# A change to a kernel

A Trainium2 kernel in raw Bass. Each change is traced through the code before it is run; then its result is given, and at the end why.

## The inputs

From the reference program:

~~~python
D_MODEL = 1024
BATCH = 1
SEQ = 512
DEPTH = 1
N_META = 16
BLOCK = 128
MLA_HEADS = 8
QK_NOPE = 64
QK_ROPE = 32
V_HEAD = 64
Q_LORA = 256
KV_LORA = 128
ROPE_THETA = 10000.0
MLA_WIDTH = MLA_HEADS * V_HEAD
CONV_CH = 512
CONV_K = 31
CONV_WIDTH = CONV_CH
MIX_WIDTH = MLA_WIDTH + CONV_WIDTH
IN_COLS = 2 * CONV_CH + Q_LORA + KV_LORA + QK_ROPE
N_KEYS = 128
N_EXPERTS = N_KEYS * N_KEYS
PEER_HEADS = 8
PEER_DK = 128
PEER_DK_HALF = PEER_DK // 2
PEER_TOPK = 16
PEER_CHUNK = 128
NORM_EPS = 1e-6
DEPTH_2 = 2
N_A_LAYERS = DEPTH_2 // 2
N_B_LAYERS = DEPTH_2 - N_A_LAYERS
CONV_WIDTH_2 = 3
FFN_HIDDEN = -(-8 * D_MODEL // (3 * 256)) * 256
N_HEADS = 16
N_KV_GROUPS = 4
HEADS_PER_GROUP = N_HEADS // N_KV_GROUPS
HEAD_DIM = 64
L_CMP = 32
D_CMP = 16
L_SLC = 64
N_SEL = 16
WINDOW = 512
CMP_HIDDEN = 256
Q_BLOCK = 64
N_KV_SETS = 6
RMS_EPS = 1e-5
NEG_INF = -1e30
FORCE_BONUS = 1e4
_drawn_inputs = setup_inputs
def setup_inputs(seed=0):
    out = dict(first_inputs(seed))
    for name, value in second_inputs(seed + 1).items():
        if name != "x":
            out[name + "_2"] = value
    return out
def setup_inputs(seed=0):
    import zlib
    import numpy as np
    out = dict(_drawn_inputs(seed))
    spreads = {}
    factors = {'g_q': 3.397,
     'b_conv_ln': 3.054,
     'g_out_attn': 3.25,
     'g_out_conv': 3.24,
     'g_ffn_norm': 7.147,
     'kv_norm_2': 8.0,
     'cmp_pe_k_2': 22.827,
     'cmp_pe_v_2': 60.604,
     'b_norm_2': 8.0,
     'f_norm_2': 3.506}
    for name, (base, spread) in spreads.items():
        noise = np.random.default_rng([zlib.crc32(name.encode()), seed]).standard_normal(out[name].shape)
        drawn = base * np.exp(spread * noise) if base else spread * noise
        out[name] = __import__('jax').numpy.asarray(drawn.astype(out[name].dtype))
    for name, factor in factors.items():
        out[name] = (out[name] * factor).astype(out[name].dtype)
    return out
~~~

## The kernel

This version passes the check below. Parts that the changes do not touch are left out, as marked.

~~~python
from contextlib import ExitStack
import numpy as np
import concourse.bass as bass
from concourse import mybir
F32 = mybir.dt.float32
F32R = mybir.dt.float32r
F16 = mybir.dt.float16
U32 = mybir.dt.uint32
ALU = mybir.AluOpType
ACT = mybir.ActivationFunctionType
AX = mybir.AxisListType.X
P = 128
# ... lines 13 to 15 left out
NMETA = 16
# ... lines 17 to 19 left out
ST = SEQ // P
# ... lines 21 to 30 left out
NK = 128
# ... lines 32 to 41 left out
HD = 64
# ... lines 43 to 61 left out
class Lined:
    def __init__(self, nc, ctx, prefix=""):
        self.nc, self.ctx, self.prefix, self.n = nc, ctx, prefix, 0
    def __call__(self, name, shape, dt=F32):
        made = self.ctx.enter_context(self.nc.sbuf_tensor(self.prefix + name, shape, dt))
        over = -(-self.nc.sbuf_base // 32) * 32 % LINE
        if over:
            self.n += 1
            self.ctx.enter_context(self.nc.sbuf_tensor(f"{self.prefix}fill{self.n}_{name}", [P, (LINE - over) // 4], F32))
        return made
class Count:
    def __init__(self, eng, sem):
        self.eng, self.sem, self.n = eng, sem, 0
# ... lines 75 to 77 left out
    def wait(self):
        self.eng.wait_ge(self.sem, self.n)
    def link(self, ins):
        self.step(ins)
        self.wait()
# ... lines 83 to 96 left out
        self.feed = Feed(nc, ctx, sb, weights(t))
# ... lines 98 to 104 left out
def weights(t):
    def gu(layer):
        return pieces(t["f_w_gu"][layer * 2 * FT * P:(layer + 1) * 2 * FT * P, :], 2 * FT, D)
    def down(layer):
        rows = pieces(t["f_w_down"][layer * DT * P:(layer + 1) * DT * P, :], DT, F)
        return [w[:, a * P:b * P] for w in rows for a, b in DOWN]
    front_tiles = {("ckv", 0): t["w_ckv"][:, :], ("krope", 0): t["w_krope"][:, :]}
    for name, where, n, cols in (("cq", "w_cq", 2, D), ("q", "w_uq", 4, 4 * P)):
        for c, w in enumerate(pieces(t[where], n, cols)):
            front_tiles[(name, c)] = w
    for c, w in enumerate(pieces(t["w_ab"], 2 * CT, D)):
        front_tiles[("ba"[c % 2], c // 2)] = w
    return [
        ("front", [front_tiles[key] for key in front_order()[0]]),
        ("peer", pieces(t["w_out"], DT, D) + pieces(t["peer_wq"], DT, D)
         + pieces(t["peer_uT"], NK, D) + pieces(t["peer_v"], NK, D)),
        ("short", pieces(t["a_w_in"], 3 * DT, D) + pieces(t["a_w_out"], DT, D)),
        ("ffn0", gu(0) + down(0)),
        ("nsain", pieces(t["w_kraw"], 8, D) + [t["w_v2"][:, i * D:(i + 1) * D] for i in range(DT // 2)]
         + pieces(t["w_q2"], DT - 1, D) + [t["w_gate2"][:, :], t["w_q2"][(DT - 1) * P:DT * P, :]]),
        ("nsaout", pieces(t["b_w_o"], DT, D)),
        ("ffn1", gu(1) + down(1)),
    ]
class Stage:
# ... lines 129 to 140 left out
    def sb(self, name, shape, dt=F32):
        return Lined(self.nc, self.ctx, f"{self.name}_")(name, shape, dt)
    def banks(self, n=8):
        return self.ctx.enter_context(self.nc.psum_tensor(f"{self.name}_psum", [P, n, 512], F32))
# ... lines 145 to 147 left out
class Feed:
    SLOTS = 3
    def __init__(self, nc, ctx, sb, parts):
        self.at = nc.sbuf_base
        self.buf = sb("w", [P, self.SLOTS, D])
        self.hi = sb("w_hi", [P, self.SLOTS, D], F32R)
        self.lo = sb("w_lo", [P, self.SLOTS, D], F32R)
        self.into = [ctx.enter_context(nc.semaphore(f"w_in{i}")) for i in range(self.SLOTS)]
        self.rounded = ctx.enter_context(nc.semaphore("w_rounded"))
        self.split = ctx.enter_context(nc.semaphore("w_split"))
        self.done = ctx.enter_context(nc.semaphore("w_done"))
        self.tiles, self.first, self.count = [], {}, {}
        for name, tiles in parts:
            self.first[name], self.count[name] = len(self.tiles), len(tiles)
            self.tiles += tiles
        self.n_loaded = self.n_rounded = self.n_split = 0
        self.splitter = None
    def load_to(self, sp, m):
        for n in range(self.n_loaded, min(m, len(self.tiles))):
            w = self.tiles[n]
            if n >= self.SLOTS:
                sp.wait_ge(self.split, n - self.SLOTS + 1)
            sp.dma_start(self.buf[:, n % self.SLOTS, 0:w.shape[1]], w).then_inc(self.into[n % self.SLOTS], 16)
        self.n_loaded = max(self.n_loaded, min(m, len(self.tiles)))
    def round_to(self, act, m):
        for n in range(self.n_rounded, min(m, len(self.tiles))):
            c, x = self.tiles[n].shape[1], n % self.SLOTS
            act.wait_ge(self.into[x], 16 * (n // self.SLOTS + 1))
            if n >= self.SLOTS:
                act.wait_ge(self.done, n - self.SLOTS + 1)
            act.activation(self.hi[:, x, 0:c], self.buf[:, x, 0:c], ACT.Copy).then_inc(self.rounded, 1)
        self.n_rounded = max(self.n_rounded, min(m, len(self.tiles)))
    def split_to(self, eng, m):
        for n in range(self.n_split, min(m, len(self.tiles))):
            c, x = self.tiles[n].shape[1], n % self.SLOTS
            if self.splitter is not eng and n:
                eng.wait_ge(self.split, n)
            self.splitter = eng
            eng.wait_ge(self.rounded, n + 1)
# ... lines 187 to 192 stand in the diff
class Part:
    def __init__(self, feed, name):
        self.feed, self.first, self.count = feed, feed.first[name], feed.count[name]
    def load_to(self, sp, m):
        self.feed.load_to(sp, self.first + m)
    def round_to(self, act, m):
# ... lines 199 to 204 stand in the diff
        eng.wait_ge(self.feed.done, self.first + n)
def product(pe, out, w, x, start, stop):
    pe.matmul(out, w[0], x[0], start=start, stop=False)
# ... lines 208 to 212 left out
class SplitLinear:
    def __init__(self, st, slots, tiles, part, name="lin"):
        self.slots, self.tiles, self.ring = slots, tiles, part
# ... lines 216 to 223 left out
        self.done = part.feed.done
        self.free = [st.sem(f"{name}_free{i}") for i in range(len(slots))]
        self.uses = s + 1
    def run(self, pe, only=None):
        for n, x in enumerate(self.tiles):
# ... lines 229 to 238 left out
            if x["folds"] > 1:
                for fold in range(x["folds"]):
                    for i, k in enumerate(x["ks"]):
# ... lines 242 to 245 left out
                        mm = product(pe, self.slots[s][:, fold, 0:pair[0].shape[-1]], (whi[:, c], wlo[:, c]), pair,
# ... lines 247 to 271 left out
class Split:
    def __init__(self, hi, lo):
        self.hi, self.lo = hi, lo
# ... lines 275 to 280 left out
    def write_all(self, dve, own, src, n, there):
        for k in range(n + 1):
            if k:
                own.wait()
# ... lines 285 to 293 left out
class Norm:
# ... lines 295 to 297 left out
        self.ps, self.parts, self.need, self.dim, self.split = ps, parts, need, n * P, split
# ... lines 299 to 350 left out
    def scale(self, dve, own, src, gain, split, out):
# ... lines 352 to 358 left out
        for j in range(self.n + 2):
# ... lines 360 to 366 left out
            own.wait()
            if j >= 2:
                dve.nop().then_inc(out, 1)
# ... lines 370 to 389 left out
class Late:
    def __init__(self, st, name, src, n, eps, gain, ps, need=None, square_gain=None, like=None, bufs=None):
# ... lines 392 to 406 left out
        self.split = st.sem(f"{name}_split")
        self.after = like
# ... lines 409 to 434 left out
    def high_on_act(self, act, to, j0=0, j1=None):
        for j in range(j0, self.n if j1 is None else j1):
            if self.need is not None:
                act.wait_ge(self.need[0], self.need[1](j))
            act.activation(to.hi[:, j, :], self.src(j), ACT.Copy, scale=self.gain(j)).then_inc(self.high, 1)
    def low_on_dve(self, dve, to, j0=0, j1=None):
        for j in range(j0, self.n if j1 is None else j1):
            dve.wait_ge(self.high, j + 1)
            dve.scalar_tensor_tensor(out=to.lo[:, j, :], in0=self.src(j), scalar=self.gain(j),
                                     in1=to.hi[:, j, :].bitcast(F32), op0=ALU.mult, op1=ALU.subtract)\
               .then_inc(self.split, 1)
# ... lines 446 to 464 left out
    def run(self, dve, own, m, there=CT):
# ... lines 466 to 488 left out
def front(kit, out):
    nc, t = kit.nc, kit.t
    with Stage(kit, "front") as st:
# ... lines 492 to 522 left out
        tiles = []
# ... lines 524 to 528 left out
        lin = SplitLinear(st, two_bank_slots(ps, 0, 3), tiles, kit.part("front"))
# ... lines 530 to 538 left out
        with nc.Block() as block:
# ... lines 540 to 555 left out
            def _(pe):
# ... lines 557 to 567 left out
                def vals(j):
                    pe.wait_ge(kv_free, HEADS // 2 if j < 2 else HEADS // 2 + j - 1)
                    lo, m = (NMETA + j * P, P) if j < ST else (0, NMETA)
# ... lines 571 to 588 left out
            def _(act):
# ... lines 590 to 593 left out
                for key in order:
# ... lines 595 to 609 left out
                    elif kind == "q" and c < 2:
# ... lines 611 to 616 left out
                        act.nop().then_inc(free, 1)
# ... lines 618 to 622 left out
                    for what, c in beside.get(key, ()):
                        if what == "kv":
# ... lines 625 to 630 left out
                            act.nop().then_inc(kv_free, 1)
# ... lines 632 to 643 left out
            def _(dve):
                own = Count(dve, own_sem)
                dve.wait_ge(gains_in, 16)
                for j in range(DT + 1):
                    if j:
                        own.wait()
# ... lines 650 to 652 left out
                    if j:
                        dve.scalar_tensor_tensor(out=hn.lo[:, j - 1, :], in0=kit.hT[:, j - 1, :],
                                                 scalar=kit.gain("g_mix_norm", j - 1), in1=hn.hi[:, j - 1, :].bitcast(F32),
                                                 op0=ALU.mult, op1=ALU.subtract).then_inc(mix.out, 1)
# ... lines 657 to 661 left out
                for key in order:
                    kind, c = key
                    if kind == "ckv":
# ... lines 665 to 667 left out
                        dve.nop().then_inc(free, 1)
                    elif kind == "cq":
# ... lines 670 to 672 left out
                        dve.nop().then_inc(free, 1)
# ... lines 674 to 677 left out
                    elif kind == "b":
# ... lines 679 to 685 left out
                        dve.nop().then_inc(free, 1)
                        if c == 0:
                            qn.variance(dve)
                    elif kind == "a":
# ... lines 690 to 693 left out
                        dve.nop().then_inc(free, 1)
# ... lines 695 to 701 left out
                    elif kind == "krope":
# ... lines 703 to 707 left out
                        own.wait()
                        dve.nop().then_inc(free, 1)
                        own.link(dve.tensor_tensor(rot[0:ROPE, 0, :], rot[0:ROPE, 0, :], rot[0:ROPE, 1, :], ALU.add))
                        dve.tensor_tensor(kr[:, :], rot[0:ROPE, 0, :], mix.rs[0:ROPE, :], ALU.mult).then_inc(kr_done, 1)
                    elif kind == "q" and c >= 2:
# ... lines 713 to 718 left out
                        own.wait()
                        dve.nop().then_inc(free, 1)
# ... lines 721 to 724 left out
                        own.wait()
                    if key in TAPS:
                        conv.run(dve, own, TAPS[key], there)
                own.wait()
class Attention:
    def __init__(self, st, items, s_slots, pt_slots, o_slots, pcols, flush, lag=2):
        self.items, self.st = items, st
# ... lines 732 to 825 left out
    def on_dve(self, dve, between=None):
        it, s, n_items = self.items, self.s, len(self.items)
        own = Count(dve, s["steps"])
        back = self.lag - 1
        for n in range(n_items + self.lag + 3):
# ... lines 831 to 845 left out
            if n < n_items:
                cn = slice(n % 4, n % 4 + 1)
                dve.wait_ge(own.sem, masked)
                dve.tensor_reduce(self.nm[:, cn], S[:, x["lo"]:x["hi"]], AX, ALU.min).then_inc(s["maxed"], 1)
            if between is not None:
                between(n)
def mla(kit, io):
    nc = kit.nc
    with Stage(kit, "mla") as st:
# ... lines 855 to 857 left out
        items = []
        off = 512 - NMETA
        for hp in range(HEADS // 2):
            for j in range(ST):
                for h in (2 * hp, 2 * hp + 1):
                    keys = (j + 1) * P
                    items.append(dict(
                        q=io["qT"][:, h, j * P:(j + 1) * P],
                        ks=[(io["kT"][:, h, 0:NMETA], off), (io["kT"][:, h, NMETA:NMETA + keys], 512)],
                        lo=off, hi=512 + keys, mask=(512 + j * P, kit.tri[:, :]),
# ... lines 868 to 889 left out
        first = conv_steps + 1
        with nc.Block() as block:
# ... lines 892 to 913 left out
            def _(act):
# ... lines 915 to 923 left out
                steps = {first + 2: lambda: ln.squares(act), first + 6: lambda: ln.take_root(act), first + 8: silu,
                         first + 12: lambda: cn.take_root(act)}
# ... lines 926 to 929 left out
            def _(dve):
                own, taps = Count(dve, own_sem), Count(dve, conv_sem)
                conv.new_stage()
                def centre():
                    dve.wait_ge(ln_sum, 1)
                    own.link(dve.tensor_scalar(mu[:, :], ps[:, 6, :], 1.0 / CC, None, ALU.mult))
                    for c in range(CT):
                        dve.tensor_tensor(acc[:, c, :], acc[:, c, :], mu[:, :], ALU.subtract).then_inc(centred, 1)
# ... lines 938 to 941 left out
                steps = {first + 1: centre, first + 3: lambda: ln.sum_on_dve(dve), first + 5: lambda: ln.variance(dve),
                         first + 7: lambda: ln.finish(dve, own), first + 9: lambda: cn.sum_on_dve(dve),
                         first + 11: lambda: cn.variance(dve), first + 13: factor,
                         first + 14: lambda: cn.scale(dve, own, cn.src, cn.gain, None, cn.out)}
                def between(n):
                    if n < conv_steps:
                        conv.run(dve, taps, per_step)
                    if n == conv_steps:
                        taps.wait()
# ... lines 951 to 961 left out
DUP = 4
GROUPS = ((64, 448), (32, 416))
STEPS = sum(n for n, first in GROUPS)
# ... lines 965 to 972 stand in the diff
    U0, V0 = 2 * DT, 2 * DT + NK
    with Stage(kit, "peer") as st:
        ps = st.banks()
# ... lines 976 to 978 left out
        def at(name, off, shape, dt=F32):
            return nc.alloc_sbuf_tensor_at(f"peer_{name}", shape, dt, offset=base + off)
        keys = at("keys", 0, [P, PH, NK])
        qT = at("qT", 4096, [P, PH, SEQ])
        sc = at("scores", 20480, [P, NS, NK])
        rest = at("rest", 28672, [P, NS, NK])
# ... lines 985 to 1007 left out
        for g, (n, first) in enumerate(GROUPS):
            s0 = sum(m for m, _ in GROUPS[:g])
            groups.append(dict(n=n, first=first, s0=s0, rep=P // n,
# ... lines 1011 to 1013 left out
        dots = at("dots", small, [P, STEPS])
        share = at("shares", small + 4 * STEPS, [P, STEPS])
        assert small + 8 * STEPS <= 46080 and 2 * DTOK * QUAD * 4 <= 26624
# ... lines 1017 to 1047 left out
        s_copied = st.sem("s_copied")
# ... lines 1049 to 1070 left out
        spread = st.sem("tokens_spread")
        fetched = [st.sem(f"expert_rows_in{i}") for i in range(ROWS)]
        row_used = st.sem("expert_rows_used")
        dotted = st.sem("dots_done")
# ... lines 1075 to 1094 left out
        tiles = [tile(("o", n), by=output(n)) for n in range(DT)]
        tiles += [tile(("q", n), lambda k: [raw.pair(slice(None), k)], need=(fn.split, lambda k: k + 1))
                  for n in range(DT)]
        lin = SplitLinear(st, one_bank_slots(ps, 6, 2) + one_bank_slots(ps, 0, 2), tiles, kit.part("peer"))
        PER = HB // 4
        TURN = Q_WEIGHTS + 1
        blocks, START, of_route = [], [], []
        for r, j in enumerate(ROUTE):
            START.append(Q_WEIGHTS * r + len(blocks))
            mine = list(range(j * P, min((j + 1) * P, DTOK), HB))
            of_route.append(range(len(blocks), len(blocks) + len(mine)))
# ... lines 1106 to 1108 left out
        score_tile, turn_tile, block_tile = {}, {}, {}
        for r in range(ST):
            for half in range(2):
                score_tile[max(START[r] - 4, 0) + half] = (r, half)
            turn_tile[START[r] + TURN] = r
            for i, b in enumerate(of_route[r]):
                block_tile[START[r] + TURN + 1 + i] = b
        n_spread = 32 * sum(x["rep"] for x in groups)
        def first_step(n):
            return EARLY + n if EARLY + n < STEPS else None
        SHARES = STEPS - EARLY + 3
        def second_step(n):
            return n - SHARES - 1 if 0 <= n - SHARES - 1 < STEPS else None
        with nc.Block() as block:
            @block.sync
            def _(sp):
                sp.dma_start(keys[:, :, :], t["peer_keys"].rearrange("p (h n) -> p h n", h=PH)).then_inc(keys_in, 16)
                sp.dma_start(iota[:, :], t["c_iota"]).then_inc(places_in, 16)
                lin.ring.load_to(sp, U0 + 3)
                sp.wait_ge(q_copied, DT)
                sp.dma_start(places[:, :, :], t["c_places"].rearrange("p (a n) -> p a n", a=TOPK)).then_inc(places_in, 16)
                lin.ring.load_to(sp, U0 + 5)
# ... lines 1131 to 1140 left out
                for c in range(NK + 1):
                    lin.ring.load_to(sp, U0 + c + 6)
# ... lines 1143 to 1146 left out
                    if c == TURN + 3:
                        sp.wait_ge(experts_known, 2)
                        sp.wait_ge(rows_copied, 1)
                        for x in groups:
                            n, t0 = x["n"], x["first"] - (SEQ - P)
                            for e in range(x["rep"]):
                                sp.dma_start(x["mine"][e * n:(e + 1) * n, :, :],
                                             chosen[t0:t0 + n, :, e * n:(e + 1) * n]).then_inc(spread, 16)
                                sp.dma_start(x["row"][e * n:(e + 1) * n, :], rows[t0:t0 + n, :]).then_inc(spread, 16)
# ... lines 1156 to 1162 left out
                    if c == NK - 6:
# ... lines 1164 to 1170 left out
                for i in range(AS):
                    sp.wait_ge(a_stored[i], 16 * len(range(i, NK, AS)))
                for n in range(AS, NK):
                    load_act(n)
                    if n % QUAD == QUAD - 2 and 2 <= n // QUAD + 1 < NK // QUAD:
                        load_gates(n // QUAD + 1)
                    lin.ring.load_to(sp, V0 + n)
                lin.ring.load_to(sp, V0 + NK + 3)
            @block.gpsimd
            def _(pool):
                def fetch(s, table):
                    if s >= ROWS:
                        pool.wait_ge(row_used, s - ROWS + 1)
                    x = group_of[s % STEPS]
                    here, at0 = x["mine"], s % STEPS - x["s0"]
                    pool.indirect_dma_start(G[:, s % ROWS, :], None, table,
                                            bass.IndirectOffsetOnAxis(here[:, 0, at0:at0 + 1], 0))\
                        .then_inc(fetched[s % ROWS], 16)
                pool.wait_ge(an.squared, 1)
                pool.tensor_tensor(an.total[:, :], an.total[:, :], an.sq[:, 0, :], ALU.add).then_inc(an.added, CT)
                lin.ring.split_to(pool, 3)
                for n in range(DT):
# ... lines 1193 to 1200 stand in the diff
                lin.run(pe, lambda n: n < 1)
                an.on_pe(pe)
                lin.run(pe, lambda n: 1 <= n < DT)
# ... lines 1204 to 1207 left out
                lin.run(pe, lambda n: n >= DT + 2)
                pe.wait_ge(keys_in, 16)
                pe.wait_ge(q_copied, DT)
                def score(r, half):
                    j = ROUTE[r]
                    pe.wait_ge(s_copied, 4 * r + 2 * half)
                    if r == 2:
                        pe.wait_ge(rows_copied, 1)
                    for h in range(PH):
                        lo = half * (P // 2)
                        mm = pe.matmul(ps[:, 4 + h // 4, (h % 4) * NK:(h % 4 + 1) * NK],
                                       qT[lo:lo + P // 2, h, j * P:(j + 1) * P], keys[lo:lo + P // 2, h, :],
                                       start=True, stop=True)
                    mm.then_inc(scored, 1)
                def turn(j):
                    pe.wait_ge(ready, j + 1)
                    if j:
                        pe.wait_ge(taken, 4 * j)
                    for i in range(3):
                        mm = pe.transpose(ps[:, 6, i * P:(i + 1) * P], three[:, i, :], kit.ident[:, :])
                    mm.then_inc(turned, 1)
                def token_rows():
                    last = slice(SEQ - P, SEQ)
                    pe.wait_ge(s_copied, 8)
                    for k in range(DT):
                        to = ps[:, 4 + k // 4, (k % 4) * P:(k % 4 + 1) * P]
                        pe.matmul(to, xn.hi[:, k, last].bitcast(F32), kit.ident[:, :], start=True, stop=False)
                        mm = pe.matmul(to, xn.lo[:, k, last].bitcast(F32), kit.ident[:, :], start=False, stop=True)
                    mm.then_inc(rows_turned, 1)
                def gate_block(b):
                    pe.wait_ge(hot, 3 * (b + 1))
                    for i in range(HB):
# ... lines 1240 to 1242 left out
                        for piece in range(2):
                            mm = pe.matmul(ps[:, 2 + m % 2, (i % 4) * NK:(i % 4 + 1) * NK], O2[:, b % 2, i, :],
# ... lines 1245 to 1247 left out
                for c in range(NK):
                    if c in score_tile:
                        score(*score_tile[c])
# ... lines 1251 to 1256 left out
                    whi, wlo = lin.ring.take(pe, U0 + c)
# ... lines 1258 to 1266 left out
                pe.wait_ge(gelued, NK)
# ... lines 1268 to 1270 left out
                for n in range(NK):
                    whi, wlo = lin.ring.take(pe, V0 + n)
                    pe.wait_ge(w_lo, n + 1)
                    if n == NK - 1:
                        pe.wait_ge(summed, 1)
                    for d in range(DT):
                        p = slice(d * P, (d + 1) * P)
                        mm = product(pe, ps[:, d, 0:DTOK], (whi[:, p], wlo[:, p]),
                                     Ws.pair(slice(None), n % WS, slice(0, DTOK)), n == 0, n == NK - 1)
# ... lines 1280 to 1289 left out
            def _(act):
                act.activation(an.sq[:, 0, :], an.src(CT - 1), ACT.Square).then_inc(an.squared, 1)
                for k in ORDER:
                    g = kit.gain("g_out_attn", k) if k < CT else 1.0
                    act.activation(mix.hi[:, k, :], io["mixT"][:, k, :], ACT.Copy, scale=g).then_inc(mix_high, 1)
# ... lines 1295 to 1304 left out
                def keep_scores(j, half):
                    act.wait_ge(scored, 2 * j + half + 1)
                    if j:
                        act.wait_ge(s_used, j)
                    for i in range(2):
                        act.activation(sc[:, :, :].rearrange("p (h a) n -> p h a n", a=2)[:, 4 * i:4 * i + 4, half, :],
                                       ps[:, 4 + i, :].rearrange("p (h n) -> p h n", h=4), ACT.Copy).then_inc(s_copied, 1)
                def keep_gates(b):
# ... lines 1313 to 1315 left out
                    for i in range(PER):
                        m = PER * b + i
                        act.wait_ge(gated, m + 1)
                        act.activation(Gs[:, s % 2, :, at0 + 4 * i:at0 + 4 * i + 4],
                                       ps[:, 2 + m % 2, :].rearrange("p (t n) -> p n t", n=NK), ACT.Copy).then_inc(gcopied, 1)
# ... lines 1321 to 1338 left out
                act.wait_ge(dotted, 1)
# ... lines 1340 to 1342 left out
            def _(dve):
# ... lines 1344 to 1369 left out
                for n in range(DT):
# ... lines 1371 to 1373 left out
                    dve.nop().then_inc(free, 1)
# ... lines 1375 to 1380 left out
                def hots(b):
# ... lines 1382 to 1384 left out
                    runs = [P, HB, NK // DUP, DUP]
# ... lines 1386 to 1393 left out
                    own.wait()
                    for piece in range(2):
                        dve.tensor_tensor(quads(O1[:, b % 2, piece, :, :]), quads(O1[:, b % 2, 1, :, :]),
# ... lines 1397 to 1403 stand in the diff
                    dve.wait_ge(fetched[s % ROWS], 16 * (s // ROWS + 1))
                    own.step(dve.scalar_tensor_tensor(out=G[:, s % ROWS, :], in0=G[:, s % ROWS, :], scalar=1.0, in1=x["row"][:, :],
                                                      op0=ALU.mult, op1=ALU.mult, accum_out=dots[:, s:s + 1]))
                    own.wait()
                    dve.nop().then_inc(row_used, 1)
                dotted_to = [0]
                def early():
                    if dotted_to[0] == 0:
                        dve.wait_ge(spread, n_spread)
                    if dotted_to[0] < EARLY:
                        first(dotted_to[0])
                        dotted_to[0] += 1
                for r, j in enumerate(ROUTE):
# ... lines 1417 to 1445 stand in the diff
                        own.step(dve.tensor_tensor(
                            cand[:, :, c0:c1].rearrange("p h (a b) -> p h a b", b=b),
                            sv[:, :, 0, a0:a1].unsqueeze(3).to_broadcast([P, PH, a1 - a0, b]),
                            sv[:, :, 1, 0:b].unsqueeze(2).to_broadcast([P, PH, a1 - a0, b]), ALU.add))
                    own.wait()
# ... lines 1451 to 1468 stand in the diff
                                      ALU.subtract).then_inc(shifted, 1)
                    picked = sel[:, :, :].rearrange("p h k -> p (h k)")
                    for i, (amount, op) in enumerate(((4, ALU.logical_shift_right), (15, ALU.bitwise_and),
                                                      (2, ALU.logical_shift_right), (3, ALU.bitwise_and))):
# ... lines 1473 to 1479 stand in the diff
                    own.link(dve.tensor_tensor(abf[:, 2:4, :], abf[:, 2:4, :], abf[:, 0:2, :], ALU.subtract))
                    own.link(dve.tensor_tensor(abf[:, 2:4, :], abf[:, 2:4, :],
                                               second[:, :].unsqueeze(1).to_broadcast([P, 2, PH * TOPK]), ALU.mult))
# ... lines 1483 to 1495 stand in the diff
                            e, e, sif[:, i, :, :].unsqueeze(2).to_broadcast([P, TOPK, TOPK, PH]), ALU.mult))
                    own.wait()
# ... lines 1498 to 1504 stand in the diff
                    dve.scalar_tensor_tensor(
                        out=three[:, 2, :].rearrange("p (k h) -> p h k", h=PH), in0=tops[:, :, :], scalar=GSCALE,
                        in1=tot[:, :].unsqueeze(2).to_broadcast([P, PH, TOPK]), op0=ALU.mult, op1=ALU.mult)\
                        .then_inc(ready, 1)
                    dve.wait_ge(ready, r + 1)
                    if r == 0:
                        dve.scalar_tensor_tensor(out=chosen[:, 0, :], in0=three[:, 0, :], scalar=float(NK), in1=three[:, 1, :],
# ... lines 1512 to 1517 left out
                    for i in range(2):
                        dve.tensor_copy(idx4[:, i, :, :], fourfold(i)).then_inc(taken, 1)
                    dve.tensor_copy(gate4[:, 0, :, :], fourfold(2)).then_inc(taken, 1)
# ... lines 1521 to 1526 stand in the diff
                        if r:
                            early()
                dve.wait_ge(turned, ST)
# ... lines 1530 to 1534 left out
                def second_of(s):
                    u = STEPS + s
                    x = group_of[s]
                    acc = x["acc"]
                    dve.wait_ge(fetched[u % ROWS], 16 * (u // ROWS + 1))
                    own.wait()
                    if s == x["s0"]:
                        ins = dve.tensor_scalar(acc[:, :], G[:, u % ROWS, :], share[:, s:s + 1], None, ALU.mult)
                    else:
                        ins = dve.scalar_tensor_tensor(out=acc[:, :], in0=G[:, u % ROWS, :], scalar=share[:, s:s + 1],
                                                       in1=acc[:, :], op0=ALU.mult, op1=ALU.add)
                    own.step(ins)
                    own.wait()
                    dve.nop().then_inc(row_used, 1)
                while ahead[0] < NK - 2:
                    weights()
                    for _ in range(2):
                        early()
                assert dotted_to[0] == EARLY
                for n in range(NK):
                    q, i = divmod(n, QUAD)
                    dve.wait_ge(a_in[n % AS], 16 * (n // AS + 1))
                    dve.wait_ge(g_in[q % 2], 16 * (q // 2 + 1))
                    x = Wf[:, n % 2, 0:DTOK]
                    if n >= 2:
                        dve.wait_ge(w_lo, n - 1)
# ... lines 1561 to 1563 left out
                    if first_step(n) is not None:
                        first(first_step(n))
                        if first_step(n) == STEPS - 1:
                            own.wait()
                            dve.nop().then_inc(dotted, 1)
# ... lines 1569 to 1574 left out
                    if second_step(n) is not None:
                        second_of(second_step(n))
                        if second_step(n) == STEPS - 1:
                            dve.nop().then_inc(summed, 1)
                    if n >= WS:
                        lin.ring.done_by(dve, V0 + n - WS + 1)
                    lin.ring.split_to(dve, V0 + n + 1)
# ... lines 1582 to 1585 left out
                lin.ring.split_to(dve, V0 + NK + 2)
# ... lines 1587 to 1590 left out
def short(kit):
    nc, t = kit.nc, kit.t
    with Stage(kit, "short") as st:
# ... lines 1594 to 1608 left out
        tiles = []
# ... lines 1610 to 1614 left out
        lin = SplitLinear(st, one_bank_slots(ps, 0, 6), tiles, kit.part("short"))
        gained = st.sem("gains_made")
        with nc.Block() as block:
# ... lines 1618 to 1639 left out
            def _(act):
# ... lines 1641 to 1652 left out
                for i in range(DT):
# ... lines 1654 to 1658 left out
                    act.nop().then_inc(free, 1)
                lin.ring.round_to(act, len(tiles) + 2)
            @block.vector
            def _(dve):
# ... lines 1663 to 1679 left out
                for i in range(DT):
# ... lines 1681 to 1683 left out
                    dve.nop().then_inc(free, 1)
# ... lines 1685 to 1694 left out
                    dve.nop().then_inc(free, 1)
# ... lines 1696 to 1698 left out
                for n in range(DT):
# ... lines 1700 to 1704 left out
                    dve.nop().then_inc(free, 1)
def ffn(kit, layer, final=None):
    nc, t = kit.nc, kit.t
    with Stage(kit, f"ffn{layer}") as st:
# ... lines 1709 to 1724 left out
        tiles = []
# ... lines 1726 to 1732 left out
        lin = SplitLinear(st, one_bank_slots(ps, 0, 7), tiles, kit.part(f"ffn{layer}"))
        with nc.Block() as block:
# ... lines 1735 to 1774 left out
            def _(dve):
# ... lines 1776 to 1778 left out
                for i in range(FT):
# ... lines 1780 to 1784 left out
                    dve.nop().then_inc(free, 1)
# ... lines 1786 to 1790 left out
                    dve.nop().then_inc(free, 1)
# ... lines 1792 to 1799 left out
                for n in range(DT):
# ... lines 1801 to 1803 left out
                    dve.nop().then_inc(free, 1)
                if last is not None:
                    last.on_dve(dve, own)
def nsa_in(kit, io):
    nc, t = kit.nc, kit.t
    with Stage(kit, "nsain") as st:
# ... lines 1810 to 1852 left out
        tiles = [tile(("k", n), x, need=(kn.split, lambda k: k + 1)) for n in range(8)]
# ... lines 1854 to 1857 left out
        lin = SplitLinear(st, one_bank_slots(ps, 0, 4), tiles, kit.part("nsain"))
# ... lines 1859 to 1863 left out
        with nc.Block() as block:
# ... lines 1865 to 1929 left out
            def _(act):
# ... lines 1931 to 1955 left out
                for j in range(DT):
                    act.activation(hn.hi[:, j, :], kit.real(j), ACT.Copy, scale=kit.gain("b_norm_2", j)).then_inc(b_high, 1)
# ... lines 1958 to 1966 left out
                for n in range(DT):
# ... lines 1968 to 1979 left out
                    if n in (2, 3):
                        for b, g in [(n - 2, g) for g in range(NG)]:
                            act.activation(k2.hi[:, b, g, :], io["kT"][:, b, g, :], ACT.Copy).then_inc(kv_high, 1)
                    if n == 4:
                        for j in range(ST):
                            if j == 0:
                                act.wait_ge(vcopied, ST)
                            act.activation(v2.hi[:, j, :], io["v"][:, j, :], ACT.Copy).then_inc(kv_high, 1)
# ... lines 1988 to 1990 left out
            def _(dve):
# ... lines 1992 to 1999 left out
                for kind in range(2):
                    for n in range(2):
                        slot, free = lin.arrived(dve, ("k", 2 * kind + n))
                        for e in range(2):
                            g, half = 2 * n + e, slice(e * HD, (e + 1) * HD)
                            own.step(dve.tensor_tensor(raw[0:HD, g, :], slot[half, 0, :], rs[half, :], ALU.mult))
                            own.step(dve.tensor_tensor(raw[HD:P, g, 0:SEQ - 1], slot[half, 0, 1:SEQ], rs[half, 1:SEQ], ALU.mult))
                        own.wait()
                        dve.nop().then_inc(free, 1)
# ... lines 2009 to 2017 left out
                    own.wait()
                    dve.nop().then_inc(x_made, 1)
                for n in range(4, 8):
                    slot, free = lin.arrived(dve, ("k", n))
                    for e in range(2):
                        half = slice(e * HD, (e + 1) * HD)
# ... lines 2024 to 2026 left out
                    dve.nop().then_inc(free, 1)
                for j in range(DT):
                    dve.wait_ge(b_high, j + 1)
                    dve.scalar_tensor_tensor(out=hn.lo[:, j, :], in0=kit.real(j), scalar=kit.gain("b_norm_2", j),
                                             in1=hn.hi[:, j, :].bitcast(F32), op0=ALU.mult, op1=ALU.subtract).then_inc(b_out, 1)
                for n in range(DT):
                    slot, free = lin.arrived(dve, ("q", n))
                    for e in range(2):
                        half = slice(e * HD, (e + 1) * HD)
                        dve.scalar_tensor_tensor(out=io["qT"][0:HD, 2 * n + e, :], in0=slot[half, 0, :], scalar=-HD ** -0.5,
                                                 in1=rs[half, :], op0=ALU.mult, op1=ALU.mult).then_inc(q_out, 1)
                    dve.wait_ge(q_out, 2 * (n + 1))
                    dve.nop().then_inc(free, 1)
# ... lines 2040 to 2056 left out
def nsa(kit, io):
    nc, t = kit.nc, kit.t
    with Stage(kit, "nsa") as st:
# ... lines 2060 to 2118 left out
        with nc.Block() as block:
# ... lines 2120 to 2201 left out
            def _(act):
                def high(src, to, at):
                    act.activation(to.hi[at], src, ACT.Copy).then_inc(hi_made, 1)
                act.activation(kc2.hi[:, :, 0:NC], io["kc"][:, :, :], ACT.Copy).then_inc(hi_made, 1)
# ... lines 2206 to 2211 left out
                for s in range(n_units + TL_ + 4):
# ... lines 2213 to 2231 left out
                    if 0 <= n < n_units:
                        g, h, i = units[n]
                        act.wait_ge(turned, n + 1)
                        if h is None:
                            if g:
                                act.wait_ge(summed, plain_to[place[(g * HPG - 1, 0)]])
                            act.activation(ptc.hi[:, :], ps[:, SB + n % TB, :], ACT.Copy).then_inc(pt_hi, 1)
                        else:
# ... lines 2240 to 2242 left out
                            act.activation(pt.hi[:, m % XS, :], ps[:, SB + n % TB, :], ACT.Copy).then_inc(pt_hi, 1)
# ... lines 2244 to 2254 left out
            def _(pool):
                for s in range(n_units + 2):
# ... lines 2257 to 2272 left out
                    if s < n_units and units[s][0] + 1 < NG:
                        g = units[s][0] + 1
                        after = s - place_c[g - 1] - 5
                        if 0 <= after < n_prep:
                            src, to, at = prepared(g)[after]
                            pool.wait_ge(hi_made, 4 + n_prep * g + after + 1)
                            pool.tensor_tensor(to.lo[at], src, to.hi[at].bitcast(F32), ALU.subtract).then_inc(lo_rest, 1)
                out_tiles.split_to(pool, 2)
            @block.vector
            def _(dve):
                own = Count(dve, own_sem)
                dve.tensor_scalar(kc2.hi[:, :, NC:KC], io["kc"][:, :, 0:1], 0.0, None, ALU.mult).then_inc(lo_first, 1)
                dve.tensor_scalar(kc2.lo[:, :, NC:KC], io["kc"][:, :, 0:1], 0.0, None, ALU.mult).then_inc(lo_first, 1)
# ... lines 2286 to 2292 left out
                dve.nop().then_inc(lo_first, 2)
# ... lines 2294 to 2344 left out
                for s in range(n_units + TL_ + 2):
                    if s < n_units:
                        reduce(s)
                    if s == 1:
                        dve.wait_ge(mask_in, 16)
                        for a in range(HPG):
                            own.link(dve.tensor_scalar(vc2.hi[:, a, :], io["vc"][:, :], mask4[:, a:a + 1], None, ALU.mult))
                            dve.nop().then_inc(vc_made, 1)
# ... lines 2353 to 2359 left out
def nsa_out(kit, io):
    nc, t = kit.nc, kit.t
    with Stage(kit, "nsaout") as st:
        ps = st.banks()
        attn = Split(st.sb("attn_hi", [P, DT, SEQ], F32R), st.sb("attn_lo", [P, DT, SEQ], F32R))
        split = st.sem("attn_split")
        lin = SplitLinear(st, one_bank_slots(ps, 0, 6),
                          [tile(("o", n), lambda k: [attn.pair(slice(None), k)], need=(split, lambda k: k + 1))
                           for n in range(DT)], kit.part("nsaout"))
        added, own_sem = st.sem("added"), st.sem("vector_steps")
        with nc.Block() as block:
# ... lines 2371 to 2383 left out
            def _(dve):
                own = Count(dve, own_sem)
                attn.write_all(dve, own, io["attnT"], DT, split)
                for n in range(DT):
# ... lines 2388 to 2390 left out
                    dve.nop().then_inc(free, 1)
# ... lines 2392 to 2553 left out
~~~

## The check

Each version is built for the chip and then run in the instruction-level simulator with its race detector on. The run must end, and the outputs must be finite and agree with the reference within bounds. A version can fail by a data race, a semaphore race, a deadlock, NaN or inf, wrong values, a read of memory that it has not written, or a refusal by the build. The simulator fills memory that was never written with NaN and refuses most reads of bytes that still belong to an earlier tile. The race detector takes semaphore waits and drains, with what follows from them, as order. Queue order serves between TensorE's matmuls and transposes, except in the row-tile case below; on another engine it does not order a compute instruction's write after an earlier compute instruction's read, whatever the distance. It also counts as data races, when nothing orders them, two engines on one PSUM bank and 32-partition quadrant, reads included; two matmuls from different row tiles of one tiling mode into one bank and quadrant; and two Pool instructions in which different Q7 cores both read or both write the same 16 partitions, the cores being counted from each operand's start partition. A wait on an engine's compute instruction covers its earlier compute instructions. Most reads of SBUF or PSUM bytes last written under another tensor's name are refused, padding included.

## Change 1, to the kernel above

~~~diff
--- before.py
+++ after.py
@@ -187,6 +187,14 @@
             eng.tensor_tensor(self.lo[:, x, 0:c], self.buf[:, x, 0:c], self.hi[:, x, 0:c].bitcast(F32),
                               ALU.subtract).then_inc(self.split, 1)
         self.n_split = max(self.n_split, min(m, len(self.tiles)))
+    def split_one(self, eng, n):
+        c, x = self.tiles[n].shape[1], n % self.SLOTS
+        eng.wait_ge(self.split, n)
+        eng.wait_ge(self.rounded, n + 1)
+        eng.tensor_tensor(self.lo[:, x, 0:c], self.buf[:, x, 0:c], self.hi[:, x, 0:c].bitcast(F32),
+                          ALU.subtract).then_inc(self.split, 1)
+        self.n_split = max(self.n_split, n + 1)
+        self.splitter = eng
     def take(self, pe, n):
         pe.wait_ge(self.split, n + 1)
         return self.hi[:, n % self.SLOTS, :], self.lo[:, n % self.SLOTS, :]
@@ -199,6 +207,8 @@
         self.feed.round_to(act, self.first + m)
     def split_to(self, eng, m):
         self.feed.split_to(eng, self.first + m)
+    def split_one(self, eng, n):
+        self.feed.split_one(eng, self.first + n)
     def take(self, pe, n):
         return self.feed.take(pe, self.first + n)
     def done_by(self, eng, n):
@@ -965,8 +975,8 @@
 DTOK = SEQ - STEPS
 ROWS = 4
 ROUTE = (3, 0, 1, 2)
-Q_WEIGHTS = 15
-EARLY = 76
+Q_WEIGHTS = 12
+EARLY = 96
 def peer(kit, io):
     nc, t = kit.nc, kit.t
     NS = 2 * PH
@@ -1193,8 +1203,19 @@
                     lin.ring.split_to(pool, n + 4)
                     fn.on_pool(pool, n, n + 1)
                 lin.ring.split_to(pool, U0 + 2)
-                pool.wait_ge(spread, n_spread)
-                for s in range(2 * STEPS):
+                fetched_to = 0
+                for r in range(ST):
+                    for n in range(Q_WEIGHTS):
+                        lin.ring.split_one(pool, U0 + START[r] + n + 2)
+                    if r == 0:
+                        pool.wait_ge(spread, n_spread)
+                        ahead = ROWS
+                    else:
+                        ahead = len(of_route[r])
+                    for s in range(fetched_to, fetched_to + ahead):
+                        fetch(s, t["peer_u"])
+                    fetched_to += ahead
+                for s in range(fetched_to, 2 * STEPS):
                     fetch(s, t["peer_u"] if s < STEPS else t["peer_v"])
             @block.tensor
             def _(pe):
@@ -1397,7 +1418,7 @@
                                           per_token(gate4[:, piece, :, :]), ALU.mult).then_inc(hot, 1)
                 def weights():
                     ahead[0] += 1
-                    lin.ring.split_to(dve, U0 + min(ahead[0] + 2, NK))
+                    lin.ring.split_one(dve, U0 + ahead[0] + 1)
                 ahead = [0]
                 def first(s):
                     x = group_of[s]
@@ -1417,29 +1438,18 @@
                     dve.wait_ge(s_copied, 4 * (r + 1))
                     for i in range(NS):
                         own.step(dve.max(svf[:, i, 0:8], sc[:, i, :]))
-                        if i == 7:
-                            weights()
                     own.wait()
-                    weights()
                     for i in range(NS):
                         own.step(dve.max_index(si[:, i, 0:8], svf[:, i, 0:8], sc[:, i, :]))
                         own.step(dve.match_replace(rest[:, i, :], svf[:, i, 0:8], sc[:, i, :], -3e38))
-                        if i % 6 == 5:
-                            weights()
                     own.wait()
                     dve.nop().then_inc(s_used, 1)
                     for i in range(NS):
                         own.step(dve.max(svf[:, i, 8:16], rest[:, i, :]))
-                        if i == 7:
-                            weights()
                     own.wait()
-                    weights()
                     for i in range(NS):
                         own.step(dve.max_index(si[:, i, 8:16], svf[:, i, 8:16], rest[:, i, :]))
-                        if i == 7:
-                            weights()
                     own.wait()
-                    weights()
                     own.step(dve.tensor_copy(sif[:, :, :, :].rearrange("p i a h -> p h i a"),
                                              si[:, :, :].rearrange("p (h i) a -> p h i a", i=2)))
                     for c0, c1, a0, a1, b in ((0, TOP4 * TOPK, 0, TOP4, TOPK), (TOP4 * TOPK, NCAND, TOP4, TOPK, TOP4)):
@@ -1451,18 +1461,15 @@
                     for h in range(PH):
                         own.step(dve.max(tops[:, h, 0:8], cand[:, h, :]))
                     own.wait()
-                    weights()
                     for h in range(PH):
                         own.step(dve.max_index(sel[:, h, 0:8], tops[:, h, 0:8], cand[:, h, :]))
                         own.step(dve.match_replace(left[:, h, :], tops[:, h, 0:8], cand[:, h, :], -3e38))
                     own.wait()
-                    weights()
                     for h in range(PH):
                         own.step(dve.max(tops[:, h, 8:16], left[:, h, :]))
                     own.wait()
                     for h in range(PH):
                         own.step(dve.max_index(sel[:, h, 8:16], tops[:, h, 8:16], left[:, h, :]))
-                    weights()
                     own.step(dve.tensor_copy(tot[:, :], tops[:, :, 0]))
                     own.wait()
                     dve.tensor_tensor(tops[:, :, :], tops[:, :, :], tot[:, :].unsqueeze(2).to_broadcast([P, PH, TOPK]),
@@ -1473,7 +1480,6 @@
                         own.step(dve.tensor_scalar(ab[:, i, :], picked, amount, None, op))
                     own.wait()
                     own.link(dve.tensor_copy(abf[:, :, :], ab[:, :, :]))
-                    weights()
                     own.step(dve.tensor_scalar(second[:, :], abf[:, 0, :], float(TOP4), None, ALU.is_ge))
                     own.step(dve.tensor_scalar(abf[:, 2, :], abf[:, 2, :], float(TOP4 - TOPK), None, ALU.add))
                     own.wait()
@@ -1483,13 +1489,11 @@
                     own.link(dve.tensor_tensor(ab16[:, :, :, :].rearrange("p i k h -> p i h k"),
                                                abf[:, 0:2, :].rearrange("p i (h k) -> p i h k", h=PH),
                                                abf[:, 2:4, :].rearrange("p i (h k) -> p i h k", h=PH), ALU.add))
-                    weights()
                     for i in range(2):
                         own.step(dve.tensor_tensor(
                             eq[:, i, :, :], ab16[:, i, :, :].rearrange("p k h -> p (k h)").unsqueeze(1)
                             .to_broadcast([P, TOPK, TOPK * PH]), places[:, :, :], ALU.is_equal))
                     own.wait()
-                    weights()
                     for i in range(2):
                         e = eq[:, i, :, :].rearrange("p a (k h) -> p a k h", h=PH)
                         own.step(dve.tensor_tensor(
@@ -1498,7 +1502,6 @@
                     for a in (8, 4, 2):
                         own.link(dve.tensor_tensor(eq[:, :, 0:a, :], eq[:, :, 0:a, :], eq[:, :, a:2 * a, :], ALU.add))
                     own.link(dve.tensor_tensor(three[:, 0:2, :], eq[:, :, 0, :], eq[:, :, 1, :], ALU.add))
-                    weights()
                     dve.wait_ge(exped, r + 1)
                     own.link(dve.tensor_reduce(tot[:, :], tops[:, :, :], AX, ALU.add))
                     own.link(dve.reciprocal(tot[:, :], tot[:, :]))
@@ -1521,6 +1524,7 @@
                     dve.wait_ge(taken, 4 * r + 3)
                     dve.tensor_tensor(gate4[:, 1, :, :], fourfold(2), gate4[:, 0, :, :], ALU.subtract).then_inc(taken, 1)
                     dve.wait_ge(taken, 4 * r + 4)
+                    ahead[0] += Q_WEIGHTS
                     for b in of_route[r]:
                         weights()
                         hots(b)
~~~

### Trace

1. Hunks in order.
 - `Feed.split_one` is new: it touches `w_split`, `w_rounded`, `lo`, `buf`, `hi`, and the Python fields `n_split` and `splitter`.
 - `Part.split_one` adds the part's offset.
 - `Q_WEIGHTS` goes 15 to 12, and `EARLY` 76 to 96. These move `START`, `TURN`, `turn_tile`, `block_tile`, `first_step`, `SHARES` and `second_step`.
 - Pool now splits 12 tiles per route and interleaves its row fetches with them.
 - DVE `weights()` uses `split_one(dve, U0 + ahead[0] + 1)`.
 - The `weights()` calls inside the top-k work are removed, and `ahead[0] += Q_WEIGHTS` is added before the blocks of each route.

2. Constants. `STEPS` = 64 + 32 = 96, and `DTOK` = 416. `HB` is left out. In the passing code route 3 has 32 tokens and the others 128 each. With `HB` = 8 the blocks are 4, 16, 16, 16. Old DVE: `ahead` after the routes = 60 + 52 = 112, then 14 trips to `NK - 2` = 126. The early calls are 48 + 28 = 76, exactly the old `EARLY`, so `HB` = 8 fits. New `START` = 0, 16, 44, 72, and `TURN` = 13.

3. Does `assert dotted_to[0] == EARLY` still hold? New `ahead` after the routes is 48 + 52 = 100, so there are 26 trips of two early calls, 52. With the 48 from blocks this makes 100, capped at 96 by `if dotted_to[0] < EARLY`. The assert passes.

4. Are all tiles split once, in order? Pool ends its earlier work at U0+1 by `split_to(pool, U0 + 2)`. Route 0 on Pool gives U0+2 to U0+13. DVE adds 12, and its first `weights()` makes `ahead` 13 and splits U0+14; the fourth splits U0+17. Pool route 1 begins at U0+16+0+2 = U0+18. DVE's last, with `ahead` = 126, is U0+127 = V0-1. Tracing leaves `n_split` = V0, so `split_to(dve, V0 + 1)` starts at V0. The coverage is exact.

5. Operands and order of `split_one`. It is the same subtract as in `split_to`, all in SBUF, which Pool may access. `wait_ge(self.split, n)` orders the two engines' increments of `w_split`. `wait_ge(self.rounded, n + 1)` follows ACT's wait on `done` at n-2, so PE has left the `lo` slot. SP reloads `buf` only after `split`. No race is found here.

6. Can DVE and PE meet in route 0? DVE splits U0+14 and U0+15 while PE needs only be done with U0+12. U0+16 needs PE done with U0+13, whose `turn` waits for `ready` at 1, already given by DVE. U0+17 needs tile 14 done, with `gate_block(0)` waiting on `hot` at 3, which `hots(0)` gives. This part moves on.

7. Now Pool's new wait. After U0+13 Pool runs `pool.wait_ge(spread, n_spread)` in route 0, before any route 1 split. Who raises `spread`? SP does, under `if c == TURN + 3`, now c = 16. But in the same trip SP first runs `lin.ring.load_to(sp, U0 + c + 6)`, up to U0+22. Its last tile is n = U0+21, with `sp.wait_ge(self.split, n - self.SLOTS + 1)`, a wait for `split` at U0+19. That count needs tile U0+18 to be split.

8. Who splits U0+18? By step 4 it is Pool, in route 1 with n = 0, which comes after the `spread` wait. DVE stops at U0+17 in route 0, and in route 1 reaches its next `weights()` (U0+30) only behind Pool's tiles. So SP at c = 16 waits for Pool, and Pool waits for the DMAs SP issues later in that trip. Could an unseen SP line raise `spread` sooner? `n_spread` counts 32 per `rep`, exactly the two 16-increment DMAs per e printed there. The cycle holds for `HB` = 8, and for 16 as well, where `START[1]` = 14 and Pool's route 1 begins even earlier, at U0+16. It would not hold for `HB` = 4, so the left-out constant rests on step 2's fit.

9. A second question is independent of `HB`: does `dotted` still rise? `first_step(n)` returns `EARLY + n if EARLY + n < STEPS else None`. With `EARLY` = 96 and `STEPS` = 96, n = 0 gives 96 < 96, false, and every later n too. Before, n = 19 gave 95.

10. The increment `dve.nop().then_inc(dotted, 1)` stands inside `if first_step(n) is not None:` and `if first_step(n) == STEPS - 1:`. Neither is ever entered now. The early path, `early()` calling `first`, raises `row_used` but not `dotted`. ACT still has `act.wait_ge(dotted, 1)`, so that wait can never be met by any printed increment. No hunk adds one.

11. What hangs on it? The work behind ACT's wait, lines 1340 to 1342, is left out; so is DVE's between the first and second passes (1569 to 1574). Even if nothing else waited on ACT, ACT's own stream stops there and the kernel cannot end.

12. Remaining places. Fetch counts: Pool issues 4 in route 0, then 16 per route, 52 in all, then the rest up to 192, each waiting `row_used` at s-3. In route 1 the fetches of s = 4 to 19 need `row_used` up to 16, and DVE's 16 early calls in that route supply 16. Pool's row fetches and splits write different buffers, `G` and `lo`. `SHARES` is 3, so `second_step` begins at n = 4 and ends at n = 99, inside `NK`. The Trainium skill, under "Debugging Trainium Hangs", names an unsatisfiable set of semaphore waits as a usual cause of a kernel hang, which is the shape seen twice here.

13. Weighing. No race or illegal operand is met on the way. The first stop expected is the Pool and SP cycle at c = 16 of the peer stage: SP waits for `w_split` at U0+19, Pool for `spread`. Were that absent, ACT would stand at `dotted` for ever. Both are hangs on every schedule. The forecast is a deadlock.

Verdict before the run: it deadlocks (chance of passing: 2 in 100).

### Result

The version deadlocked.

~~~text
DeadlockException: Deadlock detected!
simulate(): machine quiescent with 8 timeline(s) still parked — deadlock:
  Core 0: SP waits for PL, PL waits for SP.
  Core 0: SP is stuck at I-2751 (DMACopy, kernel.py:170): w_split (Sem110) is 50 and must be >= 51. PL I-3917 (TensorTensor, kernel.py:194) would add 1, but comes 9 instructions after I-3904, where PL is stuck; 434 more instructions would add to it.
  Core 0: PL is stuck at I-3904 (RegisterMove, just before kernel.py:1196): peer_tokens_spread (Sem151) is 0 and must be >= 192. SP I-2756 (DMACopy, kernel.py:1163) would add 16, but comes 3 instructions after I-2751, where SP is stuck; 11 more instructions would add to it.
  Core 0: ACT is stuck at I-13338 (EventSemaphore, just before kernel.py:1358): peer_act_stored0 (Sem136) is 80 and must be >= 96. SP I-2753 (DMACopy, kernel.py:1156) would add 16, but comes 1 instruction after I-2751, where SP is stuck; 37 more instructions would add to it.
  Core 0: DVE is stuck at I-15200 (TensorReduce, kernel.py:1506): peer_exped (Sem124) is 1 and must be >= 2. ACT I-13380 (Activation, kernel.py:1350) would add 1, but comes 29 instructions after I-13338, where ACT is stuck; 2 more instructions would add to it.
  Core 0: PE is stuck at I-5921 (EventSemaphore, just before kernel.py:217): w_split (Sem110) is 50 and must be >= 51. PL I-3917 (TensorTensor, kernel.py:194) would add 1, but comes 9 instructions after I-3904, where PL is stuck; 434 more instructions would add to it.
~~~

## Trying a fix

Step 8 found it: SP holds at w_split 50 of 51, for U0+19, and Pool at peer_tokens_spread 0 of 192. Pool must take route 1's splits before that wait. Step 10's unraised dotted is hidden behind it; DVE must raise it once early dots reach STEPS.

~~~diff
--- before.py
+++ after.py
@@ -1209,6 +1209,8 @@
                         lin.ring.split_one(pool, U0 + START[r] + n + 2)
                     if r == 0:
+                        ahead = 0
+                    elif r == 1:
                         pool.wait_ge(spread, n_spread)
-                        ahead = ROWS
+                        ahead = ROWS + len(of_route[r])
                     else:
                         ahead = len(of_route[r])
@@ -1556,4 +1558,7 @@
                         early()
                 assert dotted_to[0] == EARLY
+                if EARLY == STEPS:
+                    own.wait()
+                    dve.nop().then_inc(dotted, 1)
                 for n in range(NK):
                     q, i = divmod(n, QUAD)
~~~

Pool now splits through U0+29 before waiting on spread, and SP loads that tile only at c = 24, after the spread copies at c = 16. Route 1 then fetches rows 0 to 19, whose highest row_used count of 16 is met by DVE's 16 early calls. The dotted increment follows all 96 dots. The risk lies in left-out placements: rows_copied, ACT's rounding before dotted, and the buffers under acc, all now used earlier. Passing is somewhat likelier than failing. Chance of passing: 66 in 100.

The patched version passed the check.

The pass confirms that Pool's wait for `spread`, set behind route 1's splits, ends the cycle, and that `dotted` is raised; the patched version was not run on a chip. No run tested either hunk alone. The patch cures the fault and keeps the change, giving up only the place of the first four row fetches ahead of those splits. The forecast's worries about left-out lines did not come true.

## Why change 1 failed

The rule is the code's own: each queue takes its waits in order, so an increment placed behind a wait cannot help to meet it. Before the change Pool reached the `spread` wait with no split left to give, and DVE made the remaining splits of the part. With `EARLY` at 76, `first_step` still reached `STEPS - 1`, so `dotted` was raised. The second hang follows the same rule: a wait needs an increment that is issued, and this one stood in a branch that the new `EARLY` empties. A chip would hang too, since these waits cannot be met on any schedule; the Trainium skill, under "Debugging Trainium Hangs", names an unsatisfiable set of semaphore waits as a usual cause of a kernel hang. That is not run.

The trace in hindsight. The forecast was right, and steps 7 and 8 decided it. Step 2 inferred the left-out `HB` = 8 from a fit, and the count in the message agrees, because four route 0 blocks end DVE's splits at U0+17. Step 8's doubt about an earlier unseen raise of `spread` is settled by the message. The fault of steps 9 to 11 was not reached by the first run. The patched version supplies the missing increment and passed, but no run showed that hang by itself.

To carry over. When shared ring work is divided between engines and a wait is placed between the shares, check whether the engine that satisfies that wait must first load a tile whose slot is freed only by a share behind it. When a constant reaches its limit, as `EARLY` reaches `STEPS`, check that increments inside the now empty branch are still issued.
